# A change to a kernel

A Trainium2 kernel in raw Bass. Each change is traced through the code before it is run; then its result is given, and at the end why.

## The inputs

From the reference program:

~~~python
D_MODEL = 1024
BATCH = 1
SEQ = 256
DEPTH = 4
N_MIXERS = 3
EPS = 1e-6
SB_HEAD_DIM = 64
SB_HEADS = D_MODEL // SB_HEAD_DIM
Q_BLOCK = 128
CHUNK = 128
SG_WIDTH = D_MODEL
SG_GROUPS = 8
SG_HEAD_DIM = SG_WIDTH // SG_GROUPS
SSM_GROUP = 16
SSM_GROUPS = D_MODEL // SSM_GROUP
SSM_STATE = 64
DT_MIN = 1e-3
DT_MAX = 1e-1
D_FF = 2816
CONV_K = 3
N_A = (DEPTH + 2) // 3
N_B = (DEPTH + 1) // 3
N_C = DEPTH // 3
DEPTH_2 = 1
HEAD_DIM = 64
ROPE_DIM = HEAD_DIM // 4
ROPE_THETA = 500000.0
NORM_EPS = 1e-6
ATTN_SCALE = HEAD_DIM ** -0.5
NSA_HEADS = 8
NSA_GROUPS = 2
NSA_REP = NSA_HEADS // NSA_GROUPS
CMP_LEN = 32
CMP_STRIDE = 16
CMP_HIDDEN = 256
SEL_BLOCK = 64
SEL_TOPN = 8
WINDOW = 512
WIN_QBLOCK = 128
NSA_QCHUNK = 64
MOBA_HEADS = 8
MOBA_BLOCK = 256
MOBA_TOPK = 3
MOBA_QCHUNK = 16
PAD_MULT = 256
D_FF_2 = ((-(-8 * D_MODEL // 3)) + 255) // 256 * 256
PLE_DIM = 256
IN_COLS = sum(IN_SPLITS)
IN_CUTS = tuple(int(c) for c in np.cumsum(IN_SPLITS)[:-1])
def setup_inputs(seed=0):
    out = dict(first_inputs(seed))
    for name, value in second_inputs(seed + 1).items():
        if name != "x":
            out[name + "_2"] = value
    return out
def setup_inputs(seed=0):
    import zlib
    import numpy as np
    out = dict(_drawn_inputs(seed))
    spreads = {}
    factors = {'sg_norm_g': 2.926,
     'ssm_lam_re': 8.0,
     'ssm_log_dt': 2.749,
     'ssm_b_re': 3.601,
     'ssm_b_im': 3.583,
     'ssm_c_re': 3.63,
     'ssm_c_im': 3.501,
     'ffn_conv_b': 4.392,
     'nsa_q_gain_2': 6.33,
     'nsa_kc_gain_2': 8.0,
     'nsa_ks_gain_2': 8.0,
     'nsa_kw_gain_2': 8.0,
     'nsa_pe_k_2': 8.0,
     'nsa_pe_v_2': 3.957,
     'moba_q_gain_2': 6.347,
     'moba_k_gain_2': 7.138,
     'g_ple_2': 3.645}
    for name, (base, spread) in spreads.items():
        noise = np.random.default_rng([zlib.crc32(name.encode()), seed]).standard_normal(out[name].shape)
        drawn = base * np.exp(spread * noise) if base else spread * noise
        out[name] = __import__('jax').numpy.asarray(drawn.astype(out[name].dtype))
    for name, factor in factors.items():
        out[name] = (out[name] * factor).astype(out[name].dtype)
    return out
~~~

## The kernel

This version passes the check below. Parts that the changes do not touch are left out, as marked.

~~~python
from contextlib import ExitStack
import numpy as np
import concourse.bass as bass
from concourse import mybir
ALU = mybir.AluOpType
ACT_F = mybir.ActivationFunctionType
AX = mybir.AxisListType
F32 = mybir.dt.float32
F32R = mybir.dt.float32r
I32 = mybir.dt.int32
P = 128
T = 256
D = 1024
KT = D // P
DFF = 2816
NB = DFF // 256
EPS = 1e-6
NEG = -1.0e30
NRAW = 4
NHL = 3
# ... lines 21 to 29 stand in the diff
    "gating_dve": ("vg_mean", "vg_sq1", "vg_scaled", "sg_mid", "sg_prod"),
    "gating_act": ("vg", "vg_sq", "gu_out"),
    "norm_dve": ("part", "scaled", "x_norm", "fn", "fn_sum"),
# ... lines 33 to 58 left out
    def up(self, name, *key, by=1):
        of = SEMAPHORE.get(name, name)
        n = self.count.get(of, 0) + by
        self.count[of] = n
        assert self.value.get((name, key), n if self.final else None) == (n if self.final else None), (name, key)
        self.value[name, key] = n
        return self.handle.get(of), by
    def on(self, name, *key):
        return SEMAPHORE.get(name, name), self.value[name, key] if self.final else 0
# ... lines 68 to 70 left out
    def then_inc(self, sem, by):
        return self
# ... lines 73 to 76 left out
    def wait_ge(self, name, value):
        if self.e is not None and self.seen.get(name, 0) < value:
            self.seen[name] = value
            self.e.wait_ge(self.sig.handle[name], value)
    def matmul(self, *a, **k):
        return NOP if self.e is None else self.e.matmul(*a, **k)
    def transpose(self, *a, **k):
        return NOP if self.e is None else self.e.transpose(*a, **k)
    def activation(self, *a, **k):
        return NOP if self.e is None else self.e.activation(*a, **k)
    def preload_act_table_set(self, *a, **k):
        return NOP if self.e is None else self.e.preload_act_table_set(*a, **k)
    def tensor_tensor(self, *a, **k):
        return NOP if self.e is None else self.e.tensor_tensor(*a, **k)
    def tensor_scalar(self, *a, **k):
        return NOP if self.e is None else self.e.tensor_scalar(*a, **k)
    def scalar_tensor_tensor(self, *a, **k):
        return NOP if self.e is None else self.e.scalar_tensor_tensor(*a, **k)
# ... lines 95 to 104 left out
    def memset(self, *a, **k):
        return NOP if self.e is None else self.e.memset(*a, **k)
# ... lines 107 to 112 left out
def carve(ar, off, *dims):
    n = int(np.prod(dims))
    v = ar[:, off:off + n]
    if len(dims) == 2:
        v = v.rearrange("p (a b) -> p a b", b=dims[1])
    elif len(dims) == 3:
        v = v.rearrange("p (a b c) -> p a b c", b=dims[1], c=dims[2])
    elif len(dims) == 4:
        v = v.rearrange("p (a b c d) -> p a b c d", b=dims[1], c=dims[2], d=dims[3])
    return v
def rows(w, r0, n, c0, c1):
    return w[r0:r0 + n * P, c0:c1].rearrange("(k p) n -> p k n", p=P)
def weight_plan(A):
# ... lines 126 to 130 left out
            tile(("proj", st, i), rows(w, i * 256, 2, 0, D), 2, D)
# ... lines 132 to 140 left out
        up, dn = (A["ffn_w_up"][l], A["ffn_w_down"][l]) if l < 4 else (A["w_ffn_in_2"][0], A["w_ffn_out_2"][0])
        for blk in range(NB + 2):
            if blk < NB:
                for s in range(2):
                    tile(("up", l, s, blk), rows(up, 0, 8, s * DFF + blk * 256, s * DFF + (blk + 1) * 256), 8, 256)
# ... lines 146 to 153 left out
            tile(("gu", s), rows(win, 0, 8, s * 256, (s + 1) * 256), 8, 256)
        out_proj("gate", A["sg_w_o"][0])
    def s5():
# ... lines 157 to 159 left out
        for hf, c, s in GLU_ORDER:
            tile(("glu", hf, c, s), rows(wg, s * 512, 4, c * D + hf * 512, c * D + (hf + 1) * 512), 4, 512)
    def second():
# ... lines 163 to 173 left out
        for i, (hf, name) in enumerate(((0, "w_up_moba_2"), (0, "w_up_nsa_2"), (1, "w_up_moba_2"), (1, "w_up_nsa_2"))):
            tile(("mup", i), rows(A[name][0], 0, 4, hf * 512, (hf + 1) * 512), 4, 512)
            if i == 2:
                tile(("proj", "second", 0), rows(A["w_out_2"][0], 0, 2, 0, D), 2, D)
        for i in range(1, 4):
            tile(("proj", "second", i), rows(A["w_out_2"][0], i * 256, 2, 0, D), 2, D)
# ... lines 180 to 187 left out
class Net:
# ... lines 189 to 191 left out
        self.up, self.on = self.sig.up, self.sig.on
# ... lines 193 to 200 left out
        self.oh = sb("oh", [P, KT, T], F32R)
        self.ol = sb("ol", [P, KT, T], F32R)
        self.ar = sb("arena", [P, 10240])
        self.ar2 = sb("arena2", [P, 9216])
        self.ident = sb("ident", [P, P])
        self.ntri = sb("ntri", [P, P])
        self.nones = sb("nones", [P, P])
        self.gt = sb("gt", [P, 112])
# ... lines 209 to 213 left out
        self.mhalf = sb("mhalf", [P, 64])
        self.B = [stack.enter_context(nc.psum_tensor(f"ps{i}", [P, 512], F32)) for i in range(8)]
# ... lines 216 to 222 left out
        self.wsT = carve(self.ar2, 6144, 8, P)
    def small(self, name, n):
        if name not in self.smalls:
            self.smalls[name] = self.sm[:, self.sm_used:self.sm_used + n]
            self.sm_used += n
            assert self.sm_used <= 640
        return self.smalls[name]
    def gcol(self, i):
        return self.gt[:, i:i + 1]
# ... lines 232 to 243 left out
    def cut_hi(self, ac, key, ahead=NHL - 1):
        last = min(self.index[key] + ahead, len(self.plan) - 1)
        while self.hi_done <= last:
            i = self.hi_done
            _, _, k, n = self.plan[i]
            if i == 0:
                ac.wait_ge(*self.on("raw_first"))
                ac.activation(self.whi[0][:, 0:1024], self.raw[0][:, 0:1024], ACT_F.Copy).then_inc(*self.up("hi_first"))
                ac.wait_ge(*self.on("raw0", 0))
                ac.activation(self.whi[0][:, 1024:2048], self.raw[0][:, 1024:2048], ACT_F.Copy).then_inc(*self.up("hi", 0))
                self.hi_done = 1
                continue
            ac.wait_ge(*self.on(f"raw{i % NRAW}", i))
            if i >= NHL:
                ac.wait_ge(*self.on("tile", *self.plan[i - NHL][0]))
            ac.activation(self.whi[i % NHL][:, 0:k * n], self.raw[i % NRAW][:, 0:k * n], ACT_F.Copy).then_inc(*self.up("hi", i))
            self.hi_done += 1
    def cut_lo(self, dv, key, ahead=NHL - 1):
        last = min(self.index[key] + ahead, len(self.plan) - 1)
        while self.lo_done <= last:
            i = self.lo_done
            _, _, k, n = self.plan[i]
            s = slice(0, k * n)
            if i == 0:
                dv.wait_ge(*self.on("hi_first"))
                dv.tensor_tensor(self.wlo[0][:, 0:1024], self.raw[0][:, 0:1024], self.whi[0][:, 0:1024].bitcast(F32),
                                 ALU.subtract).then_inc(*self.up("lo_first"))
                s = slice(1024, 2048)
            dv.wait_ge(*self.on("hi", i))
            dv.tensor_tensor(self.wlo[i % NHL][:, s], self.raw[i % NRAW][:, s], self.whi[i % NHL][:, s].bitcast(F32),
                             ALU.subtract).then_inc(*self.up("lo", i))
            self.lo_done += 1
# ... lines 276 to 308 left out
    def into_residual(self, pe, w, k0, key, st, first, final):
        outs = [[self.B[4 + 2 * t + j][:, :] for j in range(2)] for t in range(2)]
        hi, lo = (self.xh, self.xl) if st == "second" else (self.oh, self.ol)
        def part(k, t, j):
# ... lines 313 to 328 left out
    def add_residual(self, dv, st, nxt, key):
        for t in range(2):
# ... lines 331 to 349 stand in the diff
                pe.wait_ge(*self.on(*m))
        w = self.tile(pe, "proj", st, i)
        for k in (i,) if st == "second" else (2 * i, 2 * i + 1):
            pe.wait_ge(*self.on("ol", st, k))
        self.into_residual(pe, w, 2 * i, ("proj", st, i), st, i == 0, i == 3)
# ... lines 355 to 357 left out
        po.affine_select(out=self.ident[:, :], in_=self.ident[:, :], compare_op=ALU.not_equal, fill=1.0, base=0,
                         pattern=[[-1, P]], channel_multiplier=1).then_inc(*self.up("const", "ident"))
        po.memset(self.nones[:, :], -1.0).then_inc(*self.up("const", "nones"))
        po.wait_ge(*self.on("const", "nones"))
        po.affine_select(out=self.ntri[:, :], in_=self.nones[:, :], compare_op=ALU.is_ge, fill=0.0, base=0,
                         pattern=[[-1, P]], channel_multiplier=1).then_inc(*self.up("const", "ntri"))
# ... lines 364 to 392 left out
    def diag(self, st):
        return carve(self.ar, 2048, 2, P) if st == "second" else carve(self.ar, 8192, 2, P)
    def wait_x(self, e, st, t, j, half=False):
# ... lines 396 to 399 left out
        else:
# ... lines 401 to 406 stand in the diff
                c = slice(j * 512, 768 if last else (j + 1) * 512)
                self.wait_x(ac, st, t, j, last)
                ac.activation(self.jk[:, t, c], self.x[:, t, c], ACT_F.Square,
                              accum_out=ss[:, 2 * t + j:2 * t + j + 1]).then_inc(*self.up("squared", st, t, j))
# ... lines 411 to 416 left out
    def turned_act(self, ac, st, gcol):
        n = KT // len(self.norm_banks(st))
        ac.wait_ge(*self.on("gains"))
        if gcol >= 64:
            ac.wait_ge(*self.on("gains2"))
        for kt in range(KT):
# ... lines 423 to 430 stand in the diff
        else:
            xb = self.x[:, 1, 768:1024]
            dv.wait_ge(*self.on("squared", st, 1, 0))
            dv.tensor_scalar(rs[:, 4:5], ss[:, 2:3], D * EPS, None, ALU.add)
            self.wait_x(dv, st, 1, 1)
            dv.tensor_tensor_reduce(self.jk[:, 1, 768:1024], xb, xb, 1.0, 0.0, ALU.mult, ALU.add, ss[:, 4:5]).then_inc(*self.up("part", st, 1, 0))
# ... lines 437 to 442 stand in the diff
        dv.tensor_scalar(dg[:, t, :], self.ident[:, :], rs[:, t:t + 1], 32.0, ALU.mult, ALU.mult).then_inc(*self.up("scaled", st, t))
    def rstd_pool(self, po, st):
        rs = self.small("rs" + st, 6)
        for t in range(2):
            po.wait_ge(*self.on("part", st, t))
            if st == "stick0":
                po.wait_ge(*self.on("const", "mhalf"))
            po.tensor_tensor(rs[:, t:t + 1], rs[:, 2 + t:3 + t], self.mhalf[:, 0:1], ALU.pow).then_inc(*self.up("rstd", st, t))
# ... lines 451 to 457 left out
    def norm_pe(self, pe, st):
        banks, dg = self.norm_banks(st), self.diag(st)
# ... lines 460 to 485 left out
        st = f"ffn{l}"
        for blk in range(NB + 2):
            if blk < NB:
                for s in range(2):
                    w = self.tile(pe, "up", l, s, blk)
# ... lines 491 to 505 left out
    def ffn_act(self, ac, l, hook=None):
        for blk in range(NB + 2):
# ... lines 508 to 541 left out
    def ffn_dve(self, dv, l, nxt, hook=None):
        st = f"ffn{l}"
        for blk in range(NB + 2):
# ... lines 545 to 582 left out
    def stick_pe(self, pe, st, early=None):
        qT, kT, v, (m_, _, w_) = self.stick_bufs()
        B, O = self.B, self.B[3]
# ... lines 586 to 646 left out
    def stick_act(self, ac, st, early=None):
        qT, kT, v, (_, ln_, w_) = self.stick_bufs()
        B, O = self.B, self.B[3]
# ... lines 650 to 687 left out
    def stick_dve(self, dv, st, nxt, early=None):
        qT, kT, v, (m_, ln_, _) = self.stick_bufs()
        B, O = self.B, self.B[3]
# ... lines 691 to 721 left out
    def stick_pool(self, po, st, early=None):
        _, _, _, (m_, _, w_) = self.stick_bufs()
        def diag(v3):
            d = v3.rearrange("p (a b) -> p a b", b=P)[:, 0:3:2, :]
            return po.affine_select(out=d, in_=d, compare_op=ALU.is_gt, fill=0.0, base=0, pattern=[[0, 2], [1, P]], channel_multiplier=-1)
# ... lines 727 to 757 left out
        B, cst = self.B, self.cst
# ... lines 759 to 780 left out
        B = self.B
# ... lines 782 to 787 left out
                        dv.tensor_copy(self.gt[:, 64:112], B[7][:, 320:368]).then_inc(*self.up("gains2"))
# ... lines 789 to 804 left out
    def gating_pe(self, pe):
        _, vg, _, _, _ = self.gating_bufs()
        B = self.B
        for blk in range(2):
            for s in range(2):
                w = self.tile(pe, "gv", blk, s)
# ... lines 811 to 816 stand in the diff
                pe.wait_ge(*self.on("gu_out", 0))
# ... lines 818 to 834 stand in the diff
        for blk in range(2):
# ... lines 836 to 838 left out
            for t in range(2):
                ac.activation(vg[:, t, blk * 512:(blk + 1) * 512], B[2 * blk + t][:, :], ACT_F.Gelu_apprx_tanh).then_inc(*self.up("vg", blk, t))
# ... lines 841 to 856 stand in the diff
        po.wait_ge(*self.on("vg_mean"))
        po.tensor_tensor(rs, ss, self.mhalf[:, 0:2], ALU.pow).then_inc(*self.up("vg_rstd"))
    def gating_dve(self, dv, nxt):
        uT, vg, bB, jk, gb = self.gating_bufs()
        ss, rs = self.small("ssg", 2), self.small("rsg", 2)
        for blk in range(2):
            for s in range(2):
                self.cut_lo(dv, ("gv", blk, s))
        dv.wait_ge(*self.on("vg", 1, 1))
        dv.wait_ge(*self.on("s5w_tab"))
        dv.tensor_tensor_reduce(jk[:, 1, :], vg[:, 1, :], vg[:, 1, :], 1.0, 0.0, ALU.mult, ALU.add, ss[:, 1:2]).then_inc(*self.up("vg_sq1"))
# ... lines 868 to 880 stand in the diff
            if g >= 3:
                dv.wait_ge(*self.on("ol", "gate", g - 3))
            dv.scalar_tensor_tensor(gbuf.rearrange("p (a b) -> p a b", b=P), self.B[g % 4][:, 0:256].rearrange("p (a b) -> p a b", b=P),
                                    self.gcol(88 + g), bB[:, g:g + 1, :].to_broadcast([P, 2, P]), ALU.mult,
                                    ALU.add).then_inc(*self.up("sg_mid", g))
            dv.wait_ge(*self.on("sg_mid", g))
            dv.wait_ge(*self.on("gu_out", g // 2))
# ... lines 888 to 895 stand in the diff
        v = [carve(self.ar2, 4608 + 32 * i, 32) for i in range(12)]
# ... lines 897 to 906 left out
    def s5_prep_bufs(self):
        a, a2 = self.ar, self.ar2
        return {"br": carve(a2, 5120, 32, 16), "bi": carve(a2, 5632, 32, 16), "Bp": a2[:, 0:4096].rearrange("p (q c i h) -> p q c i h", q=32, c=2, i=4),
                "bm": [carve(a2, 7168 + 512 * i, 32, 16) for i in range(4)], "T": carve(a, 4096, 32, 2, 64),
# ... lines 911 to 917 stand in the diff
        return self.ar2[:, 0:4096].rearrange("p (j q c s) -> p j q c s", j=8, q=4, c=2)
# ... lines 919 to 940 left out
        def ts(o, a, s1, s2, op0, op1=None):
# ... lines 942 to 985 left out
        T, (m1, m2) = b["T"], b["tm"]
# ... lines 987 to 1025 left out
    def s5_powers_pool(self, po):
        k, b, A = self.s5_views(), self.s5_prep_bufs(), self.A
        C4, em = self.s5_out(), b["em"]
        for c, name in enumerate(("ssm_c_re", "ssm_c_im")):
# ... lines 1030 to 1038 stand in the diff
                po.wait_ge(*(self.on("s5_e", d, 0) if c else self.on("s5_e", d - 1, 1) if d else self.on("s5_e0", 1)))
                po.tensor_tensor(em[0], u, lr, ALU.mult)
                po.tensor_tensor(em[1], v_, li, ALU.mult).then_inc(*self.up("s5_emul", d, c))
                po.wait_ge(*self.on("s5_emul", d, c))
                po.tensor_tensor(C4[:, c, :, d, :], em[0], em[1], op).then_inc(*self.up("s5_e", d, c))
# ... lines 1044 to 1050 stand in the diff
        def at0(blk):
            if blk == 1:
# ... lines 1053 to 1092 left out
    def s5_prep_act(self, ac, l):
# ... lines 1094 to 1102 left out
        def at1(blk):
# ... lines 1104 to 1115 left out
            if blk in self.S5_TOEP:
                h, part = self.S5_TOEP[blk]
# ... lines 1118 to 1125 left out
                ins.then_inc(*self.up("s5_toep", h, part))
                if part:
                    ac.wait_ge(*self.on("s5_toep", h, 1))
# ... lines 1129 to 1141 stand in the diff
        par, par6, nar6 = self.s5_masks()
        pi, eye = self.small("s5i", 4).bitcast(I32), self.small("s5eye", 32)
        def exponent(which):
            dv.wait_ge(*self.on("s5_exponent", which))
            dv.tensor_copy(k["ti"], k["t1"]).then_inc(*self.up("s5_int", which))
            dv.wait_ge(*self.on("s5_int", which))
# ... lines 1148 to 1162 left out
                dv.tensor_scalar(pi[:, 2:3], pi[:, 0:1], 6, 1, ALU.arith_shift_right, ALU.bitwise_and).then_inc(*self.up("s5_par", 0))
                dv.wait_ge(*self.on("s5_par", 0))
                dv.tensor_copy(par[:, 1:2], pi[:, 1:2])
                dv.tensor_copy(par6[:, 1:2], pi[:, 2:3]).then_inc(*self.up("s5_par", 1))
                dv.wait_ge(*self.on("s5_par", 1))
                dv.tensor_scalar(par[:, 0:1], par[:, 1:2], -1.0, 1.0, ALU.mult, ALU.add)
                dv.tensor_scalar(par6[:, 0:1], par6[:, 1:2], -1.0, 1.0, ALU.mult, ALU.add).then_inc(*self.up("s5_par", 2))
# ... lines 1170 to 1172 left out
                dv.tensor_reduce(eye, self.ident[:, :].rearrange("p (q n) -> p n q", q=4), AX.X, ALU.add).then_inc(*self.up("s5_par", 3))
        def at1(blk):
# ... lines 1175 to 1191 left out
            if blk == self.S5_K:
                dv.wait_ge(*self.on("s5_turned", 1, blk, 0))
                bv = banks[0][:, :].rearrange("p (j i h) -> p j i h", j=8, i=4)
                for i in range(4):
                    ins = dv.tensor_tensor(b["KT"][:, :, 3 - i, :].rearrange("p j (g h) -> p j g h", g=2),
                                           bv[:, :, i, :].unsqueeze(2).to_broadcast([P, 8, 2, 16]),
# ... lines 1198 to 1209 stand in the diff
                    ins = dv.tensor_copy(b["KP"][:, 4 * hf:4 * hf + 4, :, :].rearrange("p j q n -> p (j q n)"), banks[hf][:, :])
                ins.then_inc(*self.up("prep_out", 1, blk))
# ... lines 1212 to 1227 left out
    def s5_pe(self, pe):
        U4, _, R = self.s5_bufs()
        B = self.B
# ... lines 1231 to 1270 left out
        def glu(hf, c, s):
            w = self.tile(pe, "glu", hf, c, s)
# ... lines 1273 to 1294 left out
        drive(3)
        for j in range(8):
# ... lines 1297 to 1304 stand in the diff
            glu(hf, 1, 1)
            glu(hf, 0, 1)
    def s5_load_tab(self, ac, j):
        ac.wait_ge(*self.on("s5w_tab"))
        if j >= 3:
            ac.wait_ge(*self.on("sz_re", j - 3))
            ac.wait_ge(*self.on("csz", j - 3))
        else:
            ac.wait_ge(*self.on("s5_toep", 1, 1))
        ac.dma_start(self.s5_tab(j).rearrange("p q c t -> p (q c t)"), self.s5w[j, :, 0:512]).then_inc(*self.up(f"tab_in{j % 3}", j, by=16))
    def s5_load_toep(self, ac, j):
        for jj in range(4):
            ac.wait_ge(*self.on(f"s5w_t{jj}", 1))
        if j >= 2:
            ac.wait_ge(*self.on("y", j - 2))
        ac.dma_start(self.s5_toep(j).rearrange("p q i n -> p (q i n)"), self.s5w[j, :, 512:1024]).then_inc(*self.up(f"toep_in{j % 2}", j, by=16))
    def s5_expand(self, ac, j):
        _, par6, _ = self.s5_masks()
        ac.wait_ge(*self.on("s5_e", 3, 1))
        if j >= 2:
            ac.wait_ge(*self.on("y", j - 2))
        for c in range(2):
            for g in range(2):
                ins = ac.activation(self.s5_xc(j)[c][:, :, g, :], self.s5_out()[:, c, 4 * j:4 * j + 4, :, :].rearrange("p q d h -> p (q d) h"),
                                    ACT_F.Copy, scale=par6[:, g:g + 1])
        ins.then_inc(*self.up("s5_xc", j))
# ... lines 1331 to 1339 left out
    def s5_act(self, ac):
        _, yT, R = self.s5_bufs()
        B = self.B
        def gelu(n):
            ac.wait_ge(*self.on("y", 2 * n + 1))
            if n:
                ac.wait_ge(*self.on("ol", "s5", n - 1))
# ... lines 1347 to 1356 stand in the diff
            if j < 6:
                self.s5_load_toep(ac, j + 2)
# ... lines 1359 to 1367 stand in the diff
        for hf in range(2):
            self.cut_hi(ac, ("glu", hf, 1, 1))
            self.cut_hi(ac, ("glu", hf, 0, 1))
            for t in range(2):
                g = self.ar[:, 4096 + 512 * (2 * hf + t):4608 + 512 * (2 * hf + t)]
                ac.wait_ge(*(self.on("tile", "glu", hf, 1, 1) if t else self.on("glu_first", hf, 1, 1)))
# ... lines 1374 to 1405 left out
    def s5_dve(self, dv, nxt):
        U4, yT, R = self.s5_bufs()
        mag4, B = self.s5_views()["mag4"], self.B
# ... lines 1409 to 1439 left out
        def low(n):
            dv.wait_ge(*self.on("oh", "s5", n))
            dv.tensor_tensor(self.ol[:, 2 * n:2 * n + 2, :], yT, self.oh[:, 2 * n:2 * n + 2, :].bitcast(F32),
                             ALU.subtract).then_inc(*self.up("ol", "s5", n))
# ... lines 1444 to 1451 left out
        for n in range(2, 9):
            if n < 8:
                turn_in(n)
            scans(n - 1)
# ... lines 1456 to 1464 stand in the diff
        self.cut_lo(dv, ("glu", 1, 0, 0))
        low(3)
        self.cut_lo(dv, ("glu", 1, 1, 0))
        for hf in range(2):
            self.cut_lo(dv, ("glu", hf, 1, 1))
# ... lines 1470 to 1487 stand in the diff
             "ROTC": carve(a2, 6464, 2, 8), "REP": carve(a2, 6480, 8, 16), "BDM": carve(a2, 6608, 8), "DUP": carve(a2, 6624, 2, P),
             "PE_T": carve(a2, 6880, 2, 16), "W2": carve(a2, 6912, 2, 2, 64), "PST": carve(a2, 7168, 2, P), "BD": carve(a2, 7424, 8, 64),
             "KC": carve(a2, 7936, 2, 64), "VC": carve(a2, 8064, 2, 64), "KCT": carve(a2, 8192, 16), "HID": carve(a2, 8208, 2, 2, 30),
             "SCR": carve(a2, 8336, 256), "PS": carve(a2, 8600, 2, 256), "FG": carve(self.ar, 6144, D), "FG2": carve(self.ar, 7168, D)}
        for name, n in (("iv", 8), ("an", 24), ("sn", 24), ("cs", 24), ("rt", 24), ("pf", 3)):
            v[name] = self.small(name, n)
        v["pi"] = self.small("pi", 3).bitcast(I32)
        return v
    def nsa_prep_pool(self, po):
# ... lines 1497 to 1510 left out
        diag = CM[:, 0:3:2, :]
        po.affine_select(out=diag, in_=diag, compare_op=ALU.is_ge, fill=NEG, base=0, pattern=[[0, 2], [-1, P]], channel_multiplier=1)
        po.affine_select(out=CM2, in_=CM2, compare_op=ALU.is_ge, fill=NEG, base=-31, pattern=[[P, 2], [-16, 16]], channel_multiplier=1)
        po.affine_select(out=REP[0:16, :, :], in_=REP[0:16, :, :], compare_op=ALU.not_equal, fill=1.0, base=0,
                         pattern=[[0, 8], [-1, 16]], channel_multiplier=1)
        po.affine_select(out=BDM, in_=BDM, compare_op=ALU.is_ge, fill=0.0, base=0, pattern=[[-16, 8]],
                         channel_multiplier=1).then_inc(*self.up("nsa_const", "half"))
        po.wait_ge(*self.on("nsa_const", "half"))
        po.memset(CM2[:, :, 15:16], NEG)
        po.affine_select(out=BDM, in_=BDM, compare_op=ALU.is_ge, fill=0.0, base=15, pattern=[[16, 8]], channel_multiplier=-1)
# ... lines 1521 to 1531 left out
        po.dma_start(v["FG"], A["final_norm_g"].partition_broadcast(P)).then_inc(*self.up("fg_in", by=16))
        pos = A["positions_2"]
        po.wait_ge(*self.on("pos_zero"))
# ... lines 1535 to 1541 stand in the diff
            if blk == 4:
# ... lines 1543 to 1546 left out
                pe.transpose(b[:, 16:32], v["PST"][0:16, 1, :], self.ident[0:16, 0:16]).then_inc(*self.up("pe_turned"))
# ... lines 1548 to 1558 left out
    def nsa_prep_dve(self, dv):
        v = self.nsa_views()
        def at(blk):
# ... lines 1562 to 1584 left out
            if blk == 8:
                dv.wait_ge(*self.on("nsa_cos"))
                dv.wait_ge(*self.on("nsa_const", "all"))
                for i, n in enumerate(("cs", "sn")):
                    dv.tensor_copy(v["ROT"][:, i, :, :], v[n].rearrange("p (a b) -> p a b", b=8)[:, 0:2, :])
# ... lines 1590 to 1598 stand in the diff
        for o, lo, hi, j in parts:
# ... lines 1600 to 1648 stand in the diff
    SQ_KEY = [(name, t) for name in ("qm", "km", "qn", "kvn") for t in range(2)]
# ... lines 1650 to 1654 left out
    def mix_views(self):
        a, a2 = self.ar, self.ar2
# ... lines 1657 to 1666 left out
        st = self.small("cmp_st", 48)
# ... lines 1668 to 1671 left out
        N, V, B = self.nsa_views(), self.mix_views(), self.B
# ... lines 1673 to 1775 left out
        B, QT, VV, side = self.B, V["QT"], V["VV"], self.B[7]
# ... lines 1777 to 1876 left out
    def second_act(self, ac):
        N, V, B = self.nsa_views(), self.mix_views(), self.B
# ... lines 1879 to 1940 left out
        for i in range(4):
            self.cut_hi(ac, ("mup", i))
            if i % 2:
                for s in range(2):
                    s2 = 2 * (i // 2) + s
# ... lines 1946 to 2021 left out
    def second_dve(self, dv, nxt):
        N, V, B = self.nsa_views(), self.mix_views(), self.B
# ... lines 2024 to 2102 left out
        for i in range(4):
            br = 1 - i % 2
            self.cut_lo(dv, ("mup", i))
            for s in range(2):
                s2 = 2 * (i // 2) + s
# ... lines 2108 to 2122 left out
    def attend_dve(self, dv, N, V):
        B, side, OA = self.B, self.B[7], V["OA"]
# ... lines 2125 to 2128 left out
        def step(ins, n):
            ins.then_inc(*self.up("c_step", n))
            dv.wait_ge(*self.on("c_step", n))
        dv.wait_ge(*self.on("nsa_const", "all"))
        dv.wait_ge(*self.on("mix_out", 1))
        for n in range(28):
# ... lines 2135 to 2210 left out
            if n == 6:
# ... lines 2212 to 2215 left out
                r2 = rcp.rearrange("p (t h) -> p t h", t=2)
# ... lines 2217 to 2252 left out
        B = self.B
# ... lines 2254 to 2267 left out
        B = self.B
# ... lines 2269 to 2305 left out
    def gpsimd(self, po):
# ... lines 2307 to 2317 left out
        self.rstd_pool(po, "ffn2")
        self.rstd_pool(po, "stick1")
# ... lines 2320 to 2325 stand in the diff
        self.rstd_pool(po, "ple")
    def scalar(self, ac):
        self.hi_done = 0
# ... lines 2329 to 2346 left out
        self.norm_act(ac, "second", 104, more=lambda: ac.wait_ge(*self.on("nsa_rot")))
        self.second_act(ac)
        self.norm_act(ac, "ffn4", 72)
        self.ffn_act(ac, 4, self.p_turn_act(ac))
# ... lines 2351 to 2359 stand in the diff
        self.turned_dve(dv, "ffn0", 8)
        self.ffn_dve(dv, 0, "gate", self.s5_prep_dve(dv, 0))
# ... lines 2362 to 2437 left out
~~~

## The check

Each version is built for the chip and then run in the instruction-level simulator with its race detector on. The run must end, and the outputs must be finite and agree with the reference within bounds. A version can fail by a data race, a semaphore race, a deadlock, NaN or inf, wrong values, a read of memory that it has not written, or a refusal by the build. The simulator fills memory that was never written with NaN and refuses most reads of bytes that still belong to an earlier tile.

## Change 1, to the kernel above

~~~diff
--- before.py
+++ after.py
@@ -21,9 +21,9 @@
 MAGIC = 12582912.0
 SCALE = 64 ** -0.5
 SEMAPHORE = {name: of for of, names in {
-    "s5_prep_dve": ("s5_int", "s5_scale", "s5_par", "s5_kd", "s5_rden", "s5_zero"),
+    "s5_prep_dve": ("s5_int", "s5_scale", "s5_par", "s5_kd", "s5_rden"),
     "s5_prep_pool": ("s5_exponent", "s5_angle", "s5_den", "s5_rows", "s5_param", "s5_iota", "s5_table", "s5_mult", "s5_bmul", "s5_bp",
-                     "s5_emul", "s5_e0", "s5_e"),
+                     "s5_emul", "s5_e0", "s5_e", "s5_d", "s5_zero"),
     "trig_act": ("s5_sin", "s5_abs", "s5_cos", "nsa_sin", "nsa_abs", "nsa_cos"),
     "nsa_prep_dve": ("nsa_turn", "nsa_pos", "nsa_angle", "pos_zero", "nsa_rot"),
     "const_pool": ("const", "nsa_const", "fg2", "ws_masked"),
@@ -331,19 +331,24 @@
             for j in range(2):
                 xs, b = self.x[:, t, j * 512:(j + 1) * 512], self.B[4 + 2 * t + j]
                 if (t, j) == (1, 1):
-                    self.rstd(dv, nxt, 0)
+                    if nxt != "second":
+                        self.sums_dve(dv, nxt, 0)
+                    self.diag_dve(dv, nxt, 0)
                     dv.wait_ge(*self.on("tile", *key))
                     dv.tensor_tensor(xs[:, 0:256], b[:, 0:256], xs[:, 0:256], ALU.add).then_inc(*self.up("x_half", nxt))
                     dv.tensor_tensor(xs[:, 256:512], b[:, 256:512], xs[:, 256:512], ALU.add).then_inc(*self.up("x_new", nxt, 1, 1))
                 else:
                     dv.wait_ge(*self.on("sum", st, t, j))
                     dv.tensor_tensor(xs, b[:, :], xs, ALU.add).then_inc(*self.up("x_new", nxt, t, j))
+                    if nxt == "second" and (t, j) == (0, 1):
+                        self.final_sums_dve(dv, 0)
         self.rstd(dv, nxt, 1)
     def rstd(self, dv, st, t):
         if st == "second":
-            self.final_rstd_dve(dv, t)
+            self.final_sums_dve(dv, t)
         else:
-            self.rstd_dve(dv, st, t)
+            self.sums_dve(dv, st, t)
+        self.diag_dve(dv, st, t)
     def out_proj_pe(self, pe, st, i, more=()):
         if i == 0:
             for m in more:
@@ -401,6 +406,8 @@
             e.wait_ge(*self.on("x_new", st, t, j))
     def norm_act(self, ac, st, gcol, more=None):
         ss = self.small("ss" + st, 5)
+        if st == "s5":
+            ac.wait_ge(*self.on("s5_e", 3, 1))
         for t in range(2):
             for j in range(2):
                 last = t == j == 1
@@ -423,8 +430,8 @@
             b, c = self.turned_at(st, kt)
             ac.wait_ge(*self.on("x_turned", st, kt // n))
             ac.activation(self.xh[:, kt, :], b[:, c:c + 256], ACT_F.Copy, scale=self.gcol(gcol + kt)).then_inc(*self.up("xh", st, kt))
-    def rstd_dve(self, dv, st, t):
-        ss, rs, dg = self.small("ss" + st, 5), self.small("rs" + st, 6), self.diag(st)
+    def sums_dve(self, dv, st, t):
+        ss, rs = self.small("ss" + st, 5), self.small("rs" + st, 6)
         if t == 0:
             dv.wait_ge(*self.on("squared", st, 0, 1))
             dv.tensor_scalar(rs[:, 2:3], ss[:, 0:1], ss[:, 1:2], D * EPS, ALU.add, ALU.add).then_inc(*self.up("part", st, 0))
@@ -437,6 +444,8 @@
             dv.wait_ge(*self.on("part", st, 1, 0))
             dv.wait_ge(*self.on("squared", st, 1, 1))
             dv.tensor_scalar(rs[:, 3:4], ss[:, 4:5], ss[:, 3:4], rs[:, 4:5], ALU.add, ALU.add).then_inc(*self.up("part", st, 1))
+    def diag_dve(self, dv, st, t):
+        rs, dg = self.small("rs" + st, 6), self.diag(st)
         dv.wait_ge(*self.on("rstd", st, t))
         if st == "stick0":
             dv.wait_ge(*self.on("const", "ident"))
@@ -811,6 +820,14 @@
                 ins = self.tok_major(pe, w, 4, 4 * s, 8, self.xh, self.xl, [[B[2 * blk][:, :]], [B[2 * blk + 1][:, :]]], 512,
                                      xl_of="gate" if blk == 0 else None)
                 ins.then_inc(*self.up("tile", "gv", blk, s))
+        def spatial(g):
+            b = B[g % 4]
+            pe.wait_ge(*self.on("sg_ws", 1))
+            pe.wait_ge(*self.on("vg_scaled"))
+            if g >= 4:
+                pe.wait_ge(*self.on("sg_mid", g - 4))
+            pe.matmul(b[:, 0:P], vg[:, 0, g * P:(g + 1) * P], self.wsT[:, g, :], start=True, stop=True)
+            pe.matmul(b[:, P:T], vg[:, 1, g * P:(g + 1) * P], self.wsT[:, g, :], start=True, stop=True).then_inc(*self.up("spatial", g))
         for s in range(4):
             w = self.tile(pe, "gu", s)
             if s == 3:
@@ -818,17 +835,13 @@
             for m in range(2):
                 ins = self.feat_major(pe, w, m, 8, B[4 + s % 3][:, m * 256:(m + 1) * 256], self.xh, self.xl)
             ins.then_inc(*self.up("tile", "gu", s))
-        for g in range(8):
-            b = B[g % 4]
-            pe.wait_ge(*self.on("sg_ws", 1))
-            pe.wait_ge(*self.on("vg_scaled"))
-            if g >= 4:
-                pe.wait_ge(*self.on("sg_mid", g - 4))
-            pe.matmul(b[:, 0:P], vg[:, 0, g * P:(g + 1) * P], self.wsT[:, g, :], start=True, stop=True)
-            pe.matmul(b[:, P:T], vg[:, 1, g * P:(g + 1) * P], self.wsT[:, g, :], start=True, stop=True).then_inc(*self.up("spatial", g))
-            if g in (3, 5, 7):
-                self.out_proj_pe(pe, "gate", (g - 3) // 2, [("gu_out", 3)])
-        self.out_proj_pe(pe, "gate", 3)
+            if s == 2:
+                for g in range(4):
+                    spatial(g)
+        for g in range(4, 8):
+            spatial(g)
+        for i in range(4):
+            self.out_proj_pe(pe, "gate", i, [("gu_out", 3)])
     def gating_act(self, ac):
         uT, vg, _, jk, gb = self.gating_bufs()
         B, ss = self.B, self.small("ssg", 2)
@@ -841,16 +854,22 @@
         ac.wait_ge(*self.on("vg", 1, 0))
         ac.wait_ge(*self.on("s5w_tab"))
         ac.activation(jk[:, 0, :], vg[:, 0, :], ACT_F.Square, accum_out=ss[:, 0:1]).then_inc(*self.up("vg_sq"))
+        def high(g):
+            ac.wait_ge(*self.on("sg_prod", g))
+            ac.activation(self.oh[:, g, :], gb[g % 3], ACT_F.Copy).then_inc(*self.up("oh", "gate", g))
         for s in range(4):
             self.cut_hi(ac, ("gu", s))
+            if s == 3:
+                for g in range(4):
+                    high(g)
             ac.wait_ge(*self.on("tile", "gu", s))
             ac.activation(uT[:, 2 * s:2 * s + 2, :], B[4 + s % 3][:, :].rearrange("p (a b) -> p a b", b=256),
                           ACT_F.Gelu_apprx_tanh).then_inc(*self.up("gu_out", s))
-        for g in range(8):
-            ac.wait_ge(*self.on("sg_prod", g))
-            ac.activation(self.oh[:, g, :], gb[g % 3], ACT_F.Copy).then_inc(*self.up("oh", "gate", g))
-            if g in (3, 5, 7):
-                self.cut_hi(ac, ("proj", "gate", (g - 3) // 2))
+        for g in range(4, 8):
+            high(g)
+            if g % 2:
+                self.cut_hi(ac, ("proj", "gate", (g - 5) // 2))
+        self.cut_hi(ac, ("proj", "gate", 2))
         self.cut_hi(ac, ("proj", "gate", 3))
     def gating_pool(self, po):
         ss, rs = self.small("ssg", 2), self.small("rsg", 2)
@@ -868,13 +887,7 @@
         dv.wait_ge(*self.on("vg_sq"))
         dv.wait_ge(*self.on("vg_sq1"))
         dv.tensor_scalar(ss, ss, 1.0 / D, EPS, ALU.mult, ALU.add).then_inc(*self.up("vg_mean"))
-        for s in range(4):
-            self.cut_lo(dv, ("gu", s))
-            if s == 0:
-                dv.wait_ge(*self.on("vg_rstd"))
-                dv.tensor_scalar(vg[:, 0, :], vg[:, 0, :], rs[:, 0:1], None, ALU.mult)
-                dv.tensor_scalar(vg[:, 1, :], vg[:, 1, :], rs[:, 1:2], None, ALU.mult).then_inc(*self.up("vg_scaled"))
-        for g in range(8):
+        def product(g):
             gbuf = gb[g % 3]
             dv.wait_ge(*self.on("spatial", g))
             dv.wait_ge(*self.on("bias_in"))
@@ -888,8 +901,17 @@
             dv.tensor_tensor(gbuf, gbuf, uT[:, g, :], ALU.mult).then_inc(*self.up("sg_prod", g))
             dv.wait_ge(*self.on("oh", "gate", g))
             dv.tensor_tensor(self.ol[:, g, :], gbuf, self.oh[:, g, :].bitcast(F32), ALU.subtract).then_inc(*self.up("ol", "gate", g))
-            if g in (3, 5, 7):
-                self.cut_lo(dv, ("proj", "gate", (g - 3) // 2))
+        for s in range(4):
+            self.cut_lo(dv, ("gu", s))
+            if s == 0:
+                dv.wait_ge(*self.on("vg_rstd"))
+                dv.tensor_scalar(vg[:, 0, :], vg[:, 0, :], rs[:, 0:1], None, ALU.mult)
+                dv.tensor_scalar(vg[:, 1, :], vg[:, 1, :], rs[:, 1:2], None, ALU.mult).then_inc(*self.up("vg_scaled"))
+        for g in range(8):
+            product(g)
+            if g in (5, 7):
+                self.cut_lo(dv, ("proj", "gate", (g - 5) // 2))
+        self.cut_lo(dv, ("proj", "gate", 2))
         self.cut_lo(dv, ("proj", "gate", 3), 1)
         self.add_residual(dv, "gate", nxt, ("proj", "gate", 3))
     def s5_views(self):
@@ -911,7 +933,7 @@
                 "tm": [carve(a2, 2048 * i, 32, 64) for i in range(2)],
                 "c": [carve(a, 4096 + 1024 * i, 8, 2, 64) for i in range(2)], "E0": [carve(a, 6144 + 1024 * i, 32, 32) for i in range(2)],
                 "e0": [carve(a, 8192 + 512 * i, 32, 16) for i in range(2)], "em": [carve(t, 0, 32, 16) for t in (self.em, self.p2)],
-                "TT": a[:, 4096:6144].rearrange("p (j q i n) -> p j q i n", j=4, q=4, i=4), "KP": carve(a2, 8192, 8, 4, 32),
+                "TT": a[:, 4096:6144].rearrange("p (j q i n) -> p j q i n", j=4, q=4, i=4), "KP": carve(a2, 8192, 8, 4, 32), "DE": carve(a2, 8192, 8, 32),
                 "KT": a[:, 9216:10240].rearrange("p (j d n) -> p j d n", j=8, d=4),
                 "BM": [a[:, 6144 + 1024 * i:7168 + 1024 * i] for i in range(2)]}
     def s5_in(self):
@@ -1030,9 +1052,14 @@
             for g in range(2):
                 po.dma_start(b["c"][c][:, :, g, :], A[name][0].rearrange("(j a) h p -> (a h) j p", a=8)).then_inc(*self.up(f"c_in{2 * c + g}", by=16))
         lr, li = (k[x].unsqueeze(2).to_broadcast([P, 32, 16]) for x in ("lamr", "lami"))
+        po.wait_ge(*self.on("s5_par", 3))
+        po.wait_ge(*self.on("gains2"))
+        po.tensor_tensor(b["DE"], self.small("s5eye", 32).unsqueeze(1).to_broadcast([P, 8, 32]),
+                         self.gt[:, 96:104].unsqueeze(2).to_broadcast([P, 8, 32]), ALU.mult).then_inc(*self.up("s5_d"))
         for c in range(2):
             po.wait_ge(*self.on("prep_out", 1, 1 + c))
             po.tensor_tensor(b["e0"][c], b["E0"][c][:, :, 0:16], b["E0"][c][:, :, 16:32], ALU.add).then_inc(*self.up("s5_e0", c))
+        po.memset(self.ar[:, 4096:6144], 0.0).then_inc(*self.up("s5_zero"))
         for d in range(4):
             re, f = (C4[:, c, :, d - 1, :] if d else b["e0"][c] for c in range(2))
             for c, (u, v_, op) in enumerate(((re, f, ALU.add), (f, re, ALU.subtract))):
@@ -1044,7 +1071,7 @@
     S5_C = (1, 2)
     S5_K, S5_KP = 3, 4
     S5_B = (5, 6, 7, 8)
-    S5_TOEP = {8: (0, 0), 9: (0, 1), 10: (1, 0), 11: (1, 1)}
+    S5_TOEP = {5: (0, 0), 6: (0, 1), 8: (1, 0), 9: (1, 1)}
     TOEP = [(lag, k) for lag in range(4) for k in range(4 - lag)]
     def s5_prep_pe(self, pe, l):
         k, b = self.s5_views(), self.s5_prep_bufs()
@@ -1129,13 +1156,6 @@
                     for jj in range(4):
                         ac.dma_start(self.s5w[4 * h + jj, :, 512:1024], b["TT"][:, jj, :, :, :].rearrange("p q i n -> p (q i n)")).then_inc(
                             *self.up(f"s5w_t{jj}", h, by=16))
-            if blk == 12:
-                for j in range(2):
-                    self.s5_load_tab(ac, j)
-                for j in range(2):
-                    self.s5_load_toep(ac, j)
-                for j in range(2):
-                    self.s5_expand(ac, j)
         return at0 if l == 0 else at1
     def s5_prep_dve(self, dv, l):
         k, b = self.s5_views(), self.s5_prep_bufs()
@@ -1198,12 +1218,8 @@
                                            par.unsqueeze(1).unsqueeze(3).to_broadcast([P, 8, 2, 16]), ALU.mult)
                 ins.then_inc(*self.up("prep_out", 1, blk))
                 dv.wait_ge(*self.on("prep_out", 1, blk))
-                for j in range(8):
-                    ins = dv.scalar_tensor_tensor(b["KT"][:, j, 0, :], eye, self.gcol(96 + j), b["KT"][:, j, 0, :], ALU.mult, ALU.add)
-                ins.then_inc(*self.up("s5_kd"))
-                dv.wait_ge(*self.on("c_in0"))
-                dv.wait_ge(*self.on("s5_turned", 1, 2, 1))
-                dv.memset(self.ar[:, 4096:6144], 0.0).then_inc(*self.up("s5_zero"))
+                dv.wait_ge(*self.on("s5_d"))
+                dv.tensor_tensor(b["KT"][:, :, 0, :], b["KT"][:, :, 0, :], b["DE"], ALU.add).then_inc(*self.up("s5_kd"))
             if blk == self.S5_KP:
                 dv.wait_ge(*self.on("s5_turned", 1, blk, 0))
                 for hf in range(2):
@@ -1297,8 +1313,8 @@
             read_out(j)
             if j < 4:
                 drive(j + 4)
-            if j in (4, 5):
-                glu(0, j - 4, 0)
+            if j in (4, 6):
+                glu(0, (j - 4) // 2, 0)
         glu(1, 0, 0)
         glu(1, 1, 0)
         for hf in range(2):
@@ -1347,10 +1363,15 @@
             ac.activation(yT, B[2 + n % 2][:, :].rearrange("p (a b) -> p a b", b=256), ACT_F.Gelu_apprx_tanh).then_inc(*self.up("y_gelu", n))
             ac.wait_ge(*self.on("y_gelu", n))
             ac.activation(self.oh[:, 2 * n:2 * n + 2, :], yT, ACT_F.Copy).then_inc(*self.up("oh", "s5", n))
-        self.s5_load_tab(ac, 2)
+        for j in range(3):
+            self.s5_load_tab(ac, j)
+        for j in range(2):
+            self.s5_load_toep(ac, j)
         for s in range(4):
             self.cut_hi(ac, ("su", s))
             self.s5_unfold(ac, s, (0, 1))
+            if s < 2:
+                self.s5_expand(ac, s)
         for j in range(8):
             if j < 5:
                 self.s5_load_tab(ac, j + 3)
@@ -1359,9 +1380,9 @@
                 self.s5_expand(ac, j + 2)
             if j % 2:
                 gelu(j // 2)
-            if j == 4:
+            if j == 3:
                 self.cut_hi(ac, ("glu", 0, 0, 0))
-            if j == 6:
+            if j == 5:
                 self.cut_hi(ac, ("glu", 0, 1, 0))
         self.cut_hi(ac, ("glu", 1, 0, 0))
         self.cut_hi(ac, ("glu", 1, 1, 0))
@@ -1456,9 +1477,9 @@
             if n == 5:
                 low(0)
             if n == 6:
+                low(1)
+            if n == 7:
                 self.cut_lo(dv, ("glu", 0, 0, 0))
-            if n == 7:
-                low(1)
             if n == 8:
                 self.cut_lo(dv, ("glu", 0, 1, 0))
         low(2)
@@ -1470,18 +1491,20 @@
             self.cut_lo(dv, ("glu", hf, 0, 1), 2 - hf)
             for t in range(2):
                 g = self.ar[:, 4096 + 512 * (2 * hf + t):4608 + 512 * (2 * hf + t)]
+                if hf and t:
+                    self.sums_dve(dv, nxt, 0)
                 dv.wait_ge(*self.on("glu_gate", hf, t))
                 dv.wait_ge(*(self.on("tile", "glu", hf, 0, 1) if t else self.on("glu_first", hf, 0, 1)))
                 dv.tensor_tensor(g, g, self.glu_bank(hf, 0, t)[:, :], ALU.mult).then_inc(*self.up("glu_prod", hf, t))
                 xs = self.x[:, t, hf * 512:(hf + 1) * 512]
                 dv.wait_ge(*self.on("glu_prod", hf, t))
                 if hf and t:
-                    self.rstd_dve(dv, nxt, 0)
+                    self.diag_dve(dv, nxt, 0)
                     dv.tensor_tensor(xs[:, 0:256], xs[:, 0:256], g[:, 0:256], ALU.add).then_inc(*self.up("x_half", nxt))
                     dv.tensor_tensor(xs[:, 256:512], xs[:, 256:512], g[:, 256:512], ALU.add).then_inc(*self.up("x_new", nxt, 1, 1))
                 else:
                     dv.tensor_tensor(xs, xs, g, ALU.add).then_inc(*self.up("x_new", nxt, t, hf))
-        self.rstd_dve(dv, nxt, 1)
+        self.rstd(dv, nxt, 1)
     def nsa_views(self):
         a2 = self.ar2
         v = {"CM": carve(a2, 5632, 3, P), "CM2": carve(a2, 6016, 2, 16), "GG": carve(a2, 6048, 6, 64), "ROT": carve(a2, 6432, 2, 2, 8),
@@ -1535,7 +1558,9 @@
         po.dma_start(v["pi"][:, 0:2], pos.rearrange("b (t p) -> p (b t)", p=P), allow_slow_non_contiguous=True).then_inc(*self.up("pos_in0", by=16))
         po.dma_start(v["pi"][0:15, 2:3], pos[:, 31:T:16].rearrange("b c -> c b"), allow_slow_non_contiguous=True).then_inc(*self.up("pos_in1", by=16))
         po.wait_ge(*self.on("fg_in"))
-        po.tensor_tensor(v["FG2"], v["FG"], v["FG"], ALU.mult).then_inc(*self.up("fg2"))
+        po.tensor_tensor(v["FG2"], v["FG"], v["FG"], ALU.mult).then_inc(*self.up("fg2", "square"))
+        po.wait_ge(*self.on("fg2", "square"))
+        po.tensor_scalar(v["FG2"], v["FG2"], EPS, None, ALU.add).then_inc(*self.up("fg2"))
     def nsa_prep_pe(self, pe):
         v = self.nsa_views()
         def at(blk):
@@ -1590,9 +1615,13 @@
                     dv.tensor_copy(v["ROTC"][0:16, i, :], v[n][0:16, 16:24])
                 dv.tensor_tensor(self.gt[:, 104:112], self.gt[:, 104:112], self.gt[:, 64:72], ALU.mult).then_inc(*self.up("nsa_rot"))
         return at
-    def final_rstd_dve(self, dv, t):
+    def final_rstd_pool(self, po):
+        rs = self.small("rsf", 4)
+        po.wait_ge(*self.on("fn", 1))
+        po.tensor_tensor(rs[:, 2:4], rs[:, 0:2], self.mhalf[:, 0:2], ALU.pow).then_inc(*self.up("fn_rstd"))
+    def final_sums_dve(self, dv, t):
         st, v = "second", self.nsa_views()
-        s1, s2, rs, dg = self.small("sssecond", 5), self.small("sf2", 5), self.small("rsf", 12), self.diag("second")
+        s2, rs = self.small("sf2", 5), self.small("rs" + st, 6)
         if t == 0:
             dv.wait_ge(*self.on("fg2"))
         parts = [(0, 0, 512, 0), (1, 512, 1024, 1)] if t == 0 else [(2, 0, 512, 0), (3, 512, 768, 1), (4, 768, 1024, 2)]
@@ -1600,49 +1629,34 @@
             dv.wait_ge(*self.on("squared", st, t, j))
             dv.tensor_tensor_reduce(self.fn_junk(o), self.jk[:, t, lo:hi], v["FG2"][:, lo:hi], 1.0, 0.0, ALU.mult, ALU.add,
                                     s2[:, o:o + 1]).then_inc(*self.up("fn_sum", o))
-        n = [0]
-        def step(ins):
-            n[0] += 1
-            ins.then_inc(*self.up("fn", t, n[0]))
-            dv.wait_ge(*self.on("fn", t, n[0]))
-        o = 2 * t
-        r1, r2, m1, m2 = (rs[:, 6 * t + i:6 * t + i + 1] for i in range(4))
-        q = rs[:, 6 * t + 4:6 * t + 5]
-        step(dv.tensor_scalar(m1, s1[:, o:o + 1], s1[:, o + 1:o + 2], D * EPS, ALU.add, ALU.add))
-        if t:
-            step(dv.tensor_tensor(m1, m1, s1[:, 4:5], ALU.add))
-        dv.wait_ge(*self.on("fn_sum", 1 if t == 0 else 4))
-        dv.tensor_tensor(m2, s2[:, o:o + 1], s2[:, o + 1:o + 2], ALU.add).then_inc(*self.up("part", st, t, 0))
-        if t:
-            dv.wait_ge(*self.on("part", st, t, 0))
-            step(dv.tensor_tensor(m2, m2, s2[:, 4:5], ALU.add))
-        dv.wait_ge(*self.on("part", st, t, 0))
-        dv.wait_ge(*self.on("fn_rstd", t))
-        step(dv.tensor_scalar(m2, m2, r1, r1, ALU.mult, ALU.mult))
-        dv.tensor_scalar(m2, m2, EPS, None, ALU.add).then_inc(*self.up("part", st, t, 1))
-        dv.tensor_scalar(q, r1, 32.0, None, ALU.mult).then_inc(*self.up("part", st, t, 2))
-        dv.wait_ge(*self.on("part", st, t, 2))
-        dv.wait_ge(*self.on("rstd", st, t))
-        dv.tensor_scalar(dg[:, t, :], self.ident[:, :], q, r2, ALU.mult, ALU.mult).then_inc(*self.up("scaled", st, t))
-    def final_rstd_pool(self, po):
-        rs = self.small("rsf", 12)
-        for t in range(2):
-            r1, r2, m1, m2 = (rs[:, 6 * t + i:6 * t + i + 1] for i in range(4))
-            po.wait_ge(*self.on("part", "second", t, 0))
-            po.tensor_tensor(r1, m1, self.mhalf[:, 0:1], ALU.pow).then_inc(*self.up("fn_rstd", t))
-            po.wait_ge(*self.on("part", "second", t, 1))
-            po.tensor_tensor(r2, m2, self.mhalf[:, 0:1], ALU.pow).then_inc(*self.up("rstd", "second", t))
+            if o == 2:
+                dv.wait_ge(*self.on("fn_sum", 2))
+                dv.tensor_scalar(rs[:, 4:5], s2[:, 2:3], D * EPS * EPS, None, ALU.add).then_inc(*self.up("part", st, 1, 0))
+        if t == 0:
+            dv.wait_ge(*self.on("fn_sum", 1))
+            dv.tensor_scalar(rs[:, 2:3], s2[:, 0:1], s2[:, 1:2], D * EPS * EPS, ALU.add, ALU.add).then_inc(*self.up("part", st, 0))
+        else:
+            dv.wait_ge(*self.on("fn_sum", 4))
+            dv.wait_ge(*self.on("part", st, 1, 0))
+            dv.tensor_scalar(rs[:, 3:4], s2[:, 4:5], s2[:, 3:4], rs[:, 4:5], ALU.add, ALU.add).then_inc(*self.up("part", st, 1))
     def fn_junk(self, o):
         at = (0, 512, 1024, 1536, 1792, 2048)
         return self.ar[:, at[o]:at[o + 1]]
     def final_norm_dve(self, dv):
-        v, rs = self.nsa_views(), self.small("rsf", 12)
+        v, s1, rs = self.nsa_views(), self.small("sssecond", 5), self.small("rsf", 4)
+        dv.tensor_scalar(rs[:, 0:1], s1[:, 0:1], s1[:, 1:2], D * EPS, ALU.add, ALU.add)
+        dv.tensor_scalar(rs[:, 1:2], s1[:, 2:3], s1[:, 3:4], D * EPS, ALU.add, ALU.add).then_inc(*self.up("fn", 0))
+        dv.wait_ge(*self.on("fn", 0))
+        dv.tensor_tensor(rs[:, 1:2], rs[:, 1:2], s1[:, 4:5], ALU.add).then_inc(*self.up("fn", 1))
         self.turned_dve(dv, "second", 104)
+        dv.wait_ge(*self.on("fn_rstd"))
+        dv.tensor_scalar(rs[:, 2:4], rs[:, 2:4], 32.0, None, ALU.mult).then_inc(*self.up("fn", 2))
+        dv.wait_ge(*self.on("fn", 2))
         dv.wait_ge(*self.on("x_turned", "second", 7))
         for t in range(2):
             for c in (0, 512):
                 xs = self.x[:, t, c:c + 512]
-                ins = dv.scalar_tensor_tensor(xs, xs, rs[:, 6 * t + 4:6 * t + 5], v["FG"][:, c:c + 512], ALU.mult, ALU.mult)
+                ins = dv.scalar_tensor_tensor(xs, xs, rs[:, 2 + t:3 + t], v["FG"][:, c:c + 512], ALU.mult, ALU.mult)
         ins.then_inc(*self.up("x_norm"))
     HEADS = (("qm", 12, 8), ("km", 20, 8), ("qn", 0, 8), ("kvn", 8, 4))
     SQ_USE = {(name, t): 2 * i + t for i, name in enumerate(("qm", "km", "qn", "kvn")) for t in range(2)}
@@ -2320,6 +2334,7 @@
         self.stick_pool(po, "stick1")
         self.rstd_pool(po, "ffn3")
         self.nsa_prep_pool(po)
+        self.rstd_pool(po, "second")
         self.final_rstd_pool(po)
         self.second_pool(po)
         self.rstd_pool(po, "ffn4")
@@ -2351,9 +2366,9 @@
         self.ple_act(ac)
     def vector(self, dv):
         self.lo_done = 0
-        self.rstd_dve(dv, "stick0", 0)
+        self.rstd(dv, "stick0", 0)
         self.gains_dve(dv)
-        self.rstd_dve(dv, "stick0", 1)
+        self.rstd(dv, "stick0", 1)
         self.cut_lo(dv, ("qk", "stick0", 0, 0), 0)
         self.turned_dve(dv, "stick0", 0)
         self.stick_dve(dv, "stick0", "ffn0", self.early_dve(dv))
~~~

### Trace

1. The diff in order.
- SEMAPHORE: `s5_zero` moves to the Pool group and `s5_d` joins it.
- `add_residual`, `rstd`: split into `sums_dve` and `diag_dve`; for "second", `final_sums_dve(dv, 0)` runs after (0,1).
- `norm_act`: ScalarE waits on `s5_e` (3,1) for "s5".
- Gating, three engines: spatial 0..3 after gu 2, `high(0..3)` before gu 3's Gelu, projections last.
- `DE` at ar2 8192:8448; Pool writes it and zeroes ar 4096:6144; VectorE adds it to KT.
- `S5_TOEP` at blocks 5, 6, 8, 9; block 12's loads move into `s5_act`.
- glu order: PE at j = 4, 6; ScalarE cuts at j = 3, 5; VectorE takes `low(1)` at n = 6 and cuts at n = 7, 8.
- `s5_dve` tail: sums before the last glu gate.
- Final norm: FG2 becomes g²+EPS, `rsf` has 4 columns, Pool gains `rstd_pool(po, "second")`.

2. Does the gating order deadlock? PE finishes gu 2, then runs spatial 0..3 into B[0..3], waiting on `vg_scaled`, which VectorE posts after the s == 0 cut. VectorE's `cut_lo(("gu", 3))` needs high parts through proj 1. ScalarE makes them in `cut_hi(("gu", 3))`, whose latest tile wait is gu 2, posted before PE starts the spatial loop. `product(0..3)` needs `gu_out` 0 and 1, both posted before ScalarE enters `high(0)`. `high(g)` waits on `sg_prod`, and `product(g)` then waits on `oh` g; these alternate. PE's gu 3 needs `gu_out` 0 and weights already cut. ScalarE then waits for tile gu 3, which PE reaches without `high`. The ring closes without a cycle.

3. Gating banks and later trips. gu uses B[4 + s % 3], spatial B[0..3], and the residual B[4..7] behind `gu_out` 3. Spatial 4 reuses B[0] after `sg_mid` 0; spatial 7 needs `sg_mid` 3. Buffer gb[g % 3] for g = 3 is rewritten after `ol` 0, itself after `oh` 0. After g = 5 the cuts reach proj 2 (tile wait gu 3); after g = 7 they reach proj 3, waiting on tile proj 0. PE posts that after spatial 7 and `ol` 0, 1, both available. Each wait has an earlier producer.

4. DE and KT. Old: KT[j,0] += eye × gcol(96+j). New: DE[j,n] = eye[n] × gt[96+j], the same product, with shape [P,8,32] on both sides. Pool waits on `s5_par` 3 (eye) and `gains2` (gt 64:112); VectorE waits on `s5_d`. Does KP, ar2 8192:9216, overwrite DE too early? KP is written at block 4 by VectorE, the reader of DE, after a PE turn that consumes KT. bm[2] covers 8192:8704; the names `s5_bmul` and `s5_bp` sit in the Pool group, and the lines placing their use are left out. The lines that place gating's buffers are also left out. The printed lines show no overlap in time.

5. The zeroing by Pool. ar 4096:6144 held `c`, 4096 + 1024·i. The old waits were `c_in0` and `s5_turned` (1,2,1). Pool now runs the memset after `prep_out` (1,1) and (1,2), the evacuations that produced E0 from those turns, so the PE reads of `c` and the loads feeding them precede it. E0 (6144:8192) and e0 (8192:9216) lie outside the memset. Every printed `s5_zero` increment is now Pool's, like the rest of its semaphore, so no two engines mix.

6. Toeplitz at blocks 5 and 6. KP is finished by VectorE at block 4; `s5_zero` needs only `prep_out` (1,2). ScalarE waiting at block 5 therefore depends on earlier work. The waits inside the toep lines are left out. h = 1 begins at block 8, leaving block 7 for the stores.

7. Block 12 removed. It carried ScalarE's waits on `s5_e`, `s5w_tab` and `s5w_t`. Does an early norm write collide with Pool's scratch? The new `ac.wait_ge(*self.on("s5_e", 3, 1))` stands before the Squares. The other waits travel inside `s5_load_tab` and `s5_load_toep`, ahead of `s5_unfold`. Expand 0 and 1 precede the j loop, and tabs 0..2 are issued before tab 3.

8. glu timing. PE's glu(0,0,0) at j = 4 plausibly needs `ol` 0 and 1. `low(1)` at n = 6 needs `oh` 1, from gelu(1) at j = 3, from y(3). PE has y(3) before j = 4, and scan 3 ran at n = 4. ScalarE's j = 3 cut reaches glu index 2, with a tile wait on su 3; the j = 5 cut reaches index 3, with a wait on glu(0,0,0), posted at PE j = 4. VectorE's cut at n = 7 asks for index 2 and at n = 8 for index 3. ScalarE's j = 5 work waits on y(5), needing scan 5 at n = 6. gelu(3) needs `low(2)`, after n = 8, and the n = 8 cut needs only ScalarE's j = 5. No cycle appears.

9. s5 tail: could `sums_dve(nxt, 0)` before the last `glu_prod` stall? It needs `squared` (nxt,0,1), hence `x_new` (0,1), posted at hf = 1, t = 0. ScalarE first finishes gate (1,1), fed by PE; separate g buffers mean it does not need VectorE's last product. Part of that ScalarE code is left out; nothing printed makes it wait there.

10. Final norm algebra. Old factor: 32·r1·r2, with r1⁻² = s1 + D·EPS and r2⁻² = r1²·s2 + EPS. The product is 32·(s2 + EPS·s1 + D·EPS²)^-0.5, which equals the new sum over x²(g²+EPS) plus D·EPS². `diag_dve` supplies 32. The output factor 32·r1 comes from `rsf` 2:4. The values agree.

11. Final norm ordering. FG2 is squared, waited for, then shifted; the plain `fg2` key is the later value. `part` (second,0) and (second,1) are posted for `rstd_pool`, including the `rs[:, 4:5]` step for t = 1. s1[4] was covered by the `squared` (1,2) wait. `fn` 1 follows three writes on strict-FIFO VectorE, with a wait on `fn` 0 before the re-read; the Trainium skill warns that a same-engine read after write needs such a semaphore. Pool's pow waits on `fn` 1, VectorE on `fn_rstd` and `fn` 2. x is overwritten only after `x_turned` 7. fn_junk 0 and 1 (ar 0:1024) are written earlier, but the old code wrote them while PE could still run sum (1,1). ScalarE's Squares of row 0 do not need (1,0), so the early wait ends.

12. The riskiest new access is Pool's DE write on the shared 8192 range; `s5_d` before the KT add and the block-4 turn before KP close its visible side, leaving unseen earlier users. No fault follows from the printed lines, so the forecast is a pass.

Verdict before the run: it passes the check (chance of passing: 77 in 100).

### Result

The version passed the check. It also gave the right result on a Trainium2 chip.

## Why change 1 passed

A near version failed with a data race:

~~~text
RaceCondition: Single-core race (core 0)
WRITE(arena) without proper synchronization with prior op READ(arena) which is Pool instruction #237, but this WRITE is only synchronized with Pool instructions through #232.
Prior Instruction I-1001 :  PL TensorTensor out=[dt.float32@p2_set:[[512, 128], [1, 512]]] in=[dt.float32@arena_set+8192:[[10240, 128], [1, 512]], dt.float32@sm_set+140:[[640, 128], [1, 32], [0, 16]]] op=AluOpType.mult  update:S[s5_prep_pool]++1
[cut]
~~~

From that version to this one:

~~~diff
--- before.py
+++ after.py
@@ -407,4 +407,6 @@
     def norm_act(self, ac, st, gcol, more=None):
         ss = self.small("ss" + st, 5)
+        if st == "s5":
+            ac.wait_ge(*self.on("s5_e", 3, 1))
         for t in range(2):
             for j in range(2):
@@ -1614,4 +1616,8 @@
                 dv.tensor_tensor(self.gt[:, 104:112], self.gt[:, 104:112], self.gt[:, 64:72], ALU.mult).then_inc(*self.up("nsa_rot"))
         return at
+    def final_rstd_pool(self, po):
+        rs = self.small("rsf", 4)
+        po.wait_ge(*self.on("fn", 1))
+        po.tensor_tensor(rs[:, 2:4], rs[:, 0:2], self.mhalf[:, 0:2], ALU.pow).then_inc(*self.up("fn_rstd"))
     def final_sums_dve(self, dv, t):
         st, v = "second", self.nsa_views()
@@ -1638,11 +1644,18 @@
         return self.ar[:, at[o]:at[o + 1]]
     def final_norm_dve(self, dv):
-        v, rs = self.nsa_views(), self.small("rsf", 12)
+        v, s1, rs = self.nsa_views(), self.small("sssecond", 5), self.small("rsf", 4)
+        dv.tensor_scalar(rs[:, 0:1], s1[:, 0:1], s1[:, 1:2], D * EPS, ALU.add, ALU.add)
+        dv.tensor_scalar(rs[:, 1:2], s1[:, 2:3], s1[:, 3:4], D * EPS, ALU.add, ALU.add).then_inc(*self.up("fn", 0))
+        dv.wait_ge(*self.on("fn", 0))
+        dv.tensor_tensor(rs[:, 1:2], rs[:, 1:2], s1[:, 4:5], ALU.add).then_inc(*self.up("fn", 1))
         self.turned_dve(dv, "second", 104)
+        dv.wait_ge(*self.on("fn_rstd"))
+        dv.tensor_scalar(rs[:, 2:4], rs[:, 2:4], 32.0, None, ALU.mult).then_inc(*self.up("fn", 2))
+        dv.wait_ge(*self.on("fn", 2))
         dv.wait_ge(*self.on("x_turned", "second", 7))
         for t in range(2):
             for c in (0, 512):
                 xs = self.x[:, t, c:c + 512]
-                ins = dv.scalar_tensor_tensor(xs, xs, rs[:, 6 * t + 4:6 * t + 5], v["FG"][:, c:c + 512], ALU.mult, ALU.mult)
+                ins = dv.scalar_tensor_tensor(xs, xs, rs[:, 2 + t:3 + t], v["FG"][:, c:c + 512], ALU.mult, ALU.mult)
         ins.then_inc(*self.up("x_norm"))
     HEADS = (("qm", 12, 8), ("km", 20, 8), ("qn", 0, 8), ("kvn", 8, 4))
@@ -2323,4 +2336,5 @@
         self.nsa_prep_pool(po)
         self.rstd_pool(po, "second")
+        self.final_rstd_pool(po)
         self.second_pool(po)
         self.rstd_pool(po, "ffn4")
~~~

The rule is the message's: a write into the arena must be ordered after Pool's earlier reads of the same columns. Here block 12 has gone, and with it ScalarE's `s5_expand` calls, whose wait on `s5_e` (3,1) stood before the S5 norm. The expands now run inside `s5_act`, after `s5_unfold` for their `s`.

The message's read goes to `p2`, takes 512 columns at arena+8192 and multiplies them by 32 columns of `sm`, each broadcast over 16. That is `po.tensor_tensor(em[1], v_, li, ALU.mult)` with `v_` equal to `e0[0]`, hence d = 0, c = 1. Counting Pool compute instructions back from #237 puts #232, likely, at the new memset that posts `s5_zero`. The writer therefore knew Pool only up to the zeroing and not through the recurrence. The printed message does not name the writing instruction, and the Toeplitz wait lines are left out.

The passing version adds `ac.wait_ge(*self.on("s5_e", 3, 1))` before the first "s5" Square. `s5_e` (3,1) is the last step of the recurrence, so its reads of `e0` are over before ScalarE's S5 work and whatever depends on it. In the kernel before the change, block 12's `s5_expand` gave that order. The near version's other differences, in the final norm, do not touch this pair.

The trace in hindsight. The forecast was right. Step 7 decided it: it listed three of the removed block's waits (not `s5_toep` (1,1), which `s5_load_tab` carries) and found the new `s5_e` wait before the Squares. It did not identify the protected columns, `e0` at arena 8192:9216, or the recurrence read.

Step 6 is false: "`s5_zero` needs only `prep_out` (1,2)". On Pool's queue the memset also stands behind the waits on `s5_par` 3, `gains2` and `prep_out` (1,1).

Steps 4, 6, 7 and 9 rested partly on left-out lines; step 8 called PE's need "plausibly". The pass settles those doubts in the simulator: the shared 8192 range, the early Toeplitz stages, the new glu order and the tail sums. The reported chip run also gave the right result.

To carry over. When a block of loads or expansions moves later, list every wait it carried and check which engine still learns, before its next writes to the shared arena, that the Pool reads there have ended.
